# A change to a kernel

A Trainium2 kernel in raw Bass. Each change is traced through the code before it is run; then its result is given, and at the end why.

## The inputs

From the reference program:

~~~python
D_MODEL = 1024
BATCH = 1
SEQ = 1024
DEPTH = 1
DEC_BATCH = 8
DEC_SEQ = 1
PAST_LEN = 1024
PAGE_SIZE = 128
GROUPS = ((128, 1), (512, 4), (2048, 16))
N_GROUPS = 3
HD_A = 64
H_G = D_MODEL // 256
A_QKV = N_GROUPS * 3 * H_G * HD_A
A_OUT = H_G * HD_A
Q_BLOCK = 128
ATTN_SCALE = HD_A ** -0.5
N_BUCKETS = 32
REL_MAX_DIST = 2048
HB = D_MODEL // 128
DK = 128
DV = 128
B_QK = HB * DK
B_V = HB * DV
CONV_W = 4
CONV_DIM = 2 * B_QK + B_V
CHUNK = 64
N_IN = A_QKV + CONV_DIM + B_V + 2 * HB + 2 * D_MODEL
SPLIT_IDX = [A_QKV, A_QKV + CONV_DIM, A_QKV + CONV_DIM + B_V, A_QKV + CONV_DIM + B_V + HB,
             A_QKV + CONV_DIM + B_V + 2 * HB, A_QKV + CONV_DIM + B_V + 2 * HB + D_MODEL]
D_FF = -(-8 * D_MODEL // (3 * 256)) * 256
EPS = 1e-6
kernel_name = "hybrid_dilated_attn_gated_deltanet_decode_step"
_drawn_inputs = setup_inputs
def setup_inputs(seed: int = 0) -> dict:
    key = jax.random.key(seed)
    ks = jax.random.split(key, 22)
    f32 = jnp.float32
    nrm = lambda k, shape: jax.random.normal(k, shape, f32)
    lens = [min(w, PAST_LEN) for (w, _) in GROUPS]
    dt = jnp.exp(jax.random.uniform(ks[12], (DEPTH, HB), f32, math.log(1e-3), math.log(1e-1)))
    return {
        'x_prompt': nrm(ks[0], (BATCH, SEQ, D_MODEL)),
        'x_sample': nrm(ks[1], (DEC_BATCH, DEC_SEQ, D_MODEL)),
        'cache_kv_w128': nrm(ks[2], (DEPTH, DEC_BATCH, lens[0], 2, H_G, HD_A)),
        'cache_kv_w512': nrm(ks[3], (DEPTH, DEC_BATCH, lens[1], 2, H_G, HD_A)),
        'cache_kv_w2048': nrm(ks[4], (DEPTH, DEC_BATCH, lens[2], 2, H_G, HD_A)),
        'state_delta': 0.1 * nrm(ks[5], (DEPTH, DEC_BATCH, HB, DK, DV)),
        'state_conv': nrm(ks[6], (DEPTH, DEC_BATCH, CONV_W - 1, CONV_DIM)),
        'rel_bias': 0.5 * nrm(ks[7], (N_BUCKETS, N_GROUPS * H_G)),
        'norm_pre_mix': 1.0 + 0.02 * nrm(ks[8], (DEPTH, D_MODEL)),
        'w_in': nrm(ks[9], (DEPTH, D_MODEL, N_IN)) * D_MODEL ** -0.5,
        'conv_w': nrm(ks[10], (DEPTH, CONV_W, CONV_DIM)) * CONV_W ** -0.5,
        'a_log': jnp.log(jax.random.uniform(ks[11], (DEPTH, HB), f32, 1.0, 16.0)),
        'dt_bias': dt + jnp.log(-jnp.expm1(-dt)),
        'norm_delta': 1.0 + 0.02 * nrm(ks[13], (DEPTH, DV)),
        'w_branch_a': nrm(ks[14], (DEPTH, A_OUT, D_MODEL)) * A_OUT ** -0.5,
        'w_branch_b': nrm(ks[15], (DEPTH, B_V, D_MODEL)) * B_V ** -0.5,
        'w_out': nrm(ks[16], (DEPTH, D_MODEL, D_MODEL)) * D_MODEL ** -0.5,
        'norm_post_mix': 1.0 + 0.02 * nrm(ks[17], (DEPTH, D_MODEL)),
        'norm_pre_ffn': 1.0 + 0.02 * nrm(ks[18], (DEPTH, D_MODEL)),
        'w_ffn_in': nrm(ks[19], (DEPTH, D_MODEL, 2 * D_FF)) * D_MODEL ** -0.5,
        'w_ffn_out': nrm(ks[20], (DEPTH, D_FF, D_MODEL)) * D_FF ** -0.5,
        'norm_post_ffn': 1.0 + 0.02 * nrm(ks[21], (DEPTH, D_MODEL)),
    }
def setup_inputs(seed=0):
    import zlib
    import numpy as np
    out = dict(_drawn_inputs(seed))
    spreads = {}
    factors = {'norm_delta': 3.446, 'norm_post_mix': 3.485, 'norm_pre_ffn': 3.508, 'norm_post_ffn': 4.752}
    for name, (base, spread) in spreads.items():
        noise = np.random.default_rng([zlib.crc32(name.encode()), seed]).standard_normal(out[name].shape)
        drawn = base * np.exp(spread * noise) if base else spread * noise
        out[name] = __import__('jax').numpy.asarray(drawn.astype(out[name].dtype))
    for name, factor in factors.items():
        out[name] = (out[name] * factor).astype(out[name].dtype)
    return out
~~~

## The kernel

This version passes the check below. Parts that the changes do not touch are left out, as marked.

~~~python
import math
from contextlib import ExitStack
import concourse.bass as bass
from concourse import mybir
FP = mybir.dt.float32
FR = mybir.dt.float32r
ACT = mybir.ActivationFunctionType
ALU = mybir.AluOpType
AX = mybir.AxisListType
P = 128
D = 1024
L = 1024
NS = 8
NT = L // P
T = L + NS
KT = D // P
NG, HA, HD = 3, 4, 64
HB, DK = 8, 128
# ... lines 19 to 47 left out
def sums(per_slot):
    return [sum(per_slot[:p + 1]) for p in range(len(per_slot))]
def build(nc, a, o):
    ctx = ExitStack()
    with ctx:
        n_names = [0]
        def sb(stack, name, shape, dt=FP):
            return stack.enter_context(nc.sbuf_tensor(name, shape, dt))
        def right(stack, name, shape, dt=FP):
            return stack.enter_context(nc.sbuf_tensor(name, shape, dt, side="right"))
        def pb(stack, name):
            return stack.enter_context(nc.psum_tensor(name, [P, 512], FP))
# ... lines 60 to 93 left out
        def norm_block(row_tile, weight, memory, loads_first, loads_beside, loads_last, bias_wide, bias_products, bias_copies,
                       beta_act, beta_dve):
            rows, normed, sq, wrow = memory
            loaded = [ev("loaded"), ev("loaded")]
# ... lines 98 to 100 left out
            hi_done = [ev("hi", 2), ev("hi", 2)]
# ... lines 102 to 113 left out
            def nothing(*_):
                pass
            def nothing(*_):
                pass
            def load(sp, i, j, n, t):
                sp.wait_ge(made[j].sem, made[j].at(i, 0))
                sp.dma_start(rows[j][:n], row_tile(t)).then_inc(loaded[j].sem, 16)
            def stats(act, i, j, n, t):
                act.wait_ge(loaded[j].sem, i * 16 + 16)
# ... lines 123 to 132 left out
                nc.scalar.activation(stat[:n, j, 2:3], stat[:n, j, 1:2], ACT.Exp,
                                     scale=-0.5).then_inc(squared[j].sem, 1)
            def split_hi(act, i, j, n, t):
                for half in range(2):
                    act.wait_ge(turned[j].sem, turned[j].at(i, half + 1))
                    src = banks[2 * j + half][:].rearrange("p (k c) -> p k c", k=4)[:, :, :n]
                    nc.scalar.activation(
                        xT_hi[:, 4 * half:4 * half + 4, bass.ds(t * P, n)], src,
                        ACT.Copy).then_inc(hi_done[j].sem, 1)
# ... lines 142 to 146 left out
            def split(v, i, j, n, t):
                for half in range(2):
                    v.wait_ge(hi_done[j].sem, hi_done[j].at(i, half + 1))
# ... lines 150 to 227 left out
        def beta_decay_steps(s):
            raw = sb(s, "ba_raw", [P, KT, 16]); hi = sb(s, "ba_hi", [P, KT, 16], FR)
# ... lines 230 to 239 left out
            def load(sp):
                with nc.allow_non_contiguous_dma(reason="16 columns"):
                    sp.dma_start(raw[:], w_in[:, :, BA0:BA0 + 16]).then_inc(ld, 16)
# ... lines 243 to 267 left out
            def act_split(act):
                act.wait_ge(ld, 64)
                split_weights_hi(act, hi[:], raw[:]).then_inc(sp_hi, 1)
                nc.scalar.activation(ea[:], par[:, 0], ACT.Exp).then_inc(ac, 1)
            def act_first(act):
                for g in range(3):
                    act.wait_ge(pj, g + 1)
                    nc.scalar.activation(ch[:, g * G3:(g + 1) * G3], banks[g][:16, :G3], ACT.Copy).then_inc(evac, 1)
            def act_second(act):
# ... lines 277 to 285 left out
                nc.scalar.activation(eg_s[:].rearrange("p n h b -> p (n h b)"), banks[4][:, 2 * HB * NT:2 * HB * NT + 2 * HB * NS], ACT.Copy).then_inc(ac, 1)
                act.wait_ge(ac, 6)
                nc.scalar.activation(eg_s[:, 0], eg_s[:, 0], ACT.Exp).then_inc(ac, 1)
            def dve_split(v):
                v.wait_ge(sp_hi, 1)
                split_lo(v, lo[:], raw[:], hi[:]).then_inc(sp_lo, 1)
                nc.vector.memset(x[:], 0.0).then_inc(dv, 1)
            def dve_second(v):
# ... lines 294 to 322 left out
                part = [banks[4][:, 64 * i:64 * i + 64].rearrange("p (h c) -> p h c", h=HB) for i in range(2)]
                nc.vector.tensor_copy(stage_g[:, 1], part[0]).then_inc(dv, 1)
                nc.vector.tensor_copy(gls[:], part[1]).then_inc(dv, 1)
# ... lines 326 to 355 left out
        def bias_steps(s, res):
# ... lines 357 to 359 left out
            def load(act):
# ... lines 361 to 385 left out
        def attention_block(used, begun, hd, hd_keys, hd_rest):
            with ExitStack() as s:
# ... lines 388 to 442 left out
                def first_loads(sp):
                    for half, loaded in ((slice(0, 4), kv_first), (slice(4, KT), kv_ld)):
                        sp.dma_start(kv_raw[:, half], w_in[:, half, Q:Q + KV]).then_inc(loaded, 16)
# ... lines 446 to 456 left out
                def inc(ins, name):
                    ins.then_inc(E[name].sem, 1)
# ... lines 459 to 499 left out
                def head_read_out(act, n):
# ... lines 501 to 505 left out
                    nc.scalar.activation(pre[m - 2][:, 3 + g * G3:3 + (g + 1) * G3], banks[early_bank[n % 2]][:, :G3],
                                         ACT.Copy).then_inc(evac[g].sem, 1)
# ... lines 508 to 523 left out
                def _(sp):
                    def load(g, part):
# ... lines 526 to 682 left out
                def _(act):
# ... lines 684 to 722 left out
                    def tile(g, t, fill):
# ... lines 724 to 742 left out
                        if g == AHEAD and t == NT - 1:
                            for m in range(1):
                                act.wait_ge(evac[2].sem, evac[2].at(0, m + 3))
                                nc.scalar.activation(conv_new[:, m * HB:m * HB + 1], pre[m][:, L:L + 3 + NS].unsqueeze(1),
                                                     ACT.Copy).then_inc(cn.sem, 1)
# ... lines 748 to 753 left out
                    nc.scalar.activation(kv_hi[:, :4], kv_raw[:, :4], ACT.Copy).then_inc(kv_half, 1)
                    act.wait_ge(kv_ld, 16)
                    inc(nc.scalar.activation(kv_hi[:, 4:], kv_raw[:, 4:], ACT.Copy), "kv_hi")
# ... lines 757 to 822 left out
        class Chain:
            def __init__(self, eng, sem_):
                self.eng, self.sem, self.n, self.marks = eng, sem_, 0, {}
            def step(self, ins, mark=None):
                self.n += 1
                ins.then_inc(self.sem, 1)
# ... lines 829 to 833 left out
        def pair_block(name, turns, nk_a, rhs_a, rhs_b, w_a, w_b, gates, out_scr, prelude, used, last_y, after):
            next_weights, next_rows, next_w0_hi, next_w0_lo, next_hi, next_lo = after
            nk = nk_a + KT
            with ExitStack() as s, nc.Block() as block:
                raw = [sb(s, f"{name}_raw{j}", [P, nk, P]) for j in range(2)]
                hi = [sb(s, f"{name}_hi{j}", [P, nk, P], FR) for j in range(2)]
# ... lines 840 to 844 left out
                loaded = [sem("p_loaded") for _ in range(2)]; gate_in = [sem("p_gates") for _ in range(2)]
                hi_done = [sem("p_hi") for _ in range(2)]; lo_done = [sem("p_lo") for _ in range(2)]
# ... lines 847 to 868 left out
                def _(sp):
                    with sp.Fori(0, turns // 2) as i:
                        for j in range(2):
                            n = 2 * i + j
                            sp.wait_ge(lo_done[j], 1 + i)
                            sp.dma_start(raw[j][:, :nk_a], w_a(n)).then_inc(loaded[j], 16)
                            sp.dma_start(raw[j][:, nk_a:], w_b(n)).then_inc(loaded[j], 16)
# ... lines 876 to 890 left out
                def _(pe):
# ... lines 892 to 898 left out
                    with pe.Fori(0, turns // 2) as i:
                        for j in range(2):
                            n = 2 * i + j
                            pe.wait_ge(lo_done[j], 1 + i + 1)
                            for c in range(3):
                                pe.wait_ge(drained[c], 1 + n)
                                for k in range(KT):
                                    passes(banks[3 + c][:, :G3], hi[j][:, nk_a + k], lo[j][:, nk_a + k],
                                           rhs_b[0][:, k, cs[c]], rhs_b[1][:, k, cs[c]], k == 0, k == KT - 1)
                                pe.wait_ge(a_lo, 3)
                                for k in range(nk_a):
                                    last = passes(banks[c][:, :G3], hi[j][:, k], lo[j][:, k], rhs_a[0][:, k, cs[c]],
                                                  rhs_a[1][:, k, cs[c]], k == 0, k == nk_a - 1)
                                last.then_inc(group[c] if c < 2 else tile_done[j], 1)
                def act_split(act, i, j):
                    act.wait_ge(tile_done[j], 1 + i)
                    act.wait_ge(loaded[j], 32 * i + 32)
                    nc.scalar.activation(hi[j][:], raw[j][:], ACT.Copy).then_inc(hi_done[j], 1)
                def act_join(act, i, j):
                    if not gates:
                        act.wait_ge(joined[j], 1 + i)
                        for c in range(3):
                            group_done(act, i, j, c)
                            nc.scalar.activation(ta[j][:, cs[c]], banks[c][:, :G3], ACT.Tanh, scale=0.5
# ... lines 923 to 941 left out
                def dve_split(v, i, j):
                    v.wait_ge(hi_done[j], i + 1)
                    split_lo(v, lo[j][:], raw[j][:], hi[j][:]).then_inc(lo_done[j], 1)
# ... lines 945 to 986 left out
                        next_lo(v)
                    turns_of(v, dve_split, dve_join, beside)
            return stored[1], 16 + 16 * (turns // 2)
        def ffn_block(w_gate, w_up, first_hi, first_lo, raw, sums, after):
# ... lines 991 to 997 stand in the diff
                lo = first_lo, sb(s, "f_lo1", [P, 7, 4, P], FR)
                plus, minus = sb(s, "f_plus", [P, P], FR), sb(s, "f_minus", [P, P], FR)
                u2 = [sb(s, f"f_u{p}", [P, Q]) for p in range(2)]; c22 = [sb(s, f"f_c22{p}", [P, Q]) for p in range(2)]
                c12 = [sb(s, f"f_c12{p}", [P, Q]) for p in range(2)]; c21 = [sb(s, f"f_c21{p}", [P, Q]) for p in range(2)]
# ... lines 1002 to 1004 left out
                loaded, summed, hi_done, lo_done = sem("f_ld"), sem("f_sum"), sem("f_hi"), sem("f_lo")
# ... lines 1006 to 1043 left out
                def sums_act(act, n):
                    for m, (bank, _, _, (dst, _)) in enumerate(sums_of_x(n)):
                        act.wait_ge(t_sum, 4 * n + m + 1)
                        nc.scalar.activation(dst, bank, ACT.Copy).then_inc(t_hid, 1)
                def sums_dve(v, n):
                    for m, (bank, _, _, (h, dst)) in enumerate(sums_of_x(n)):
                        v.wait_ge(t_hid, 4 * n + m + 1)
                        nc.vector.tensor_tensor(dst, bank, h.bitcast(FP), ALU.subtract).then_inc(t_lod, 1)
                @block.sync
                def _(sp):
                    with sp.Fori(0, turns) as n:
                        sp.wait_ge(lo_done, 3 + 3 * n)
                        sp.dma_start(raw[:, 0], w_gate(n)).then_inc(loaded, 16)
                        sp.dma_start(raw[:, 1], w_up(n)).then_inc(loaded, 16)
# ... lines 1058 to 1061 left out
                def _(pe):
                    start(pe, 3, *second)
                    sums_pe(pe)
                    def product(bank, a, j, x_hi, x_lo, opens):
                        for k in range(4):
                            nc.tensor.matmul(bank, lo[j][:, a, k], x_hi[:, k], start=opens and k == 0, stop=False,
                                             skip_group_check=True)
                            nc.tensor.matmul(bank, hi[j][:, a, k], x_lo[:, k], start=False, stop=False,
                                             skip_group_check=True)
                            last = nc.tensor.matmul(bank, hi[j][:, a, k], x_hi[:, k], start=False, stop=k == 3,
                                                    skip_group_check=True)
                        return last
                    def run(n, j, more):
                        pe.wait_ge(lo_done, 3 + 3 * n + 3)
                        for p in range(2):
# ... lines 1077 to 1080 left out
                            product(bank_c[p], S1, j, xT_hi[:, up, c2[p]], xT_lo[:, up, c2[p]], True)
                            pe.wait_ge(drained[p], 3 * n + 2)
                            product(bank_d[p], S3, j, t_hi[:, 1, :, q], t_lo[:, 1, :, q], True)
                            pe.wait_ge(drained[p], 3 * n + 3)
                            product(bank_a[p], A11, j, xT_hi[:, up, c1[p]], xT_lo[:, up, c1[p]], True
# ... lines 1086 to 1093 left out
                            product(bank_a[p], A12, j, xT_hi[:, down, c1[p]], xT_lo[:, down, c1[p]], False
                                    ).then_inc(second[p], 1)
                    parity(pe, run)
                @block.scalar
# ... lines 1098 to 1111 stand in the diff
                        nc.scalar.activation(c22[p][:], bank_c[p], ACT.Copy).then_inc(copied[p], 1)
                    def run(n, j, more):
                        copies(n, 0)
                        if more:
                            act.wait_ge(second[1], 3 * n + 3)
                            prepare(n + 1, 1 - j)
# ... lines 1118 to 1121 left out
                        for p in range(2):
                            act.wait_ge(drained[p], 3 + 3 * n + 2)
                            nc.scalar.activation(t2[p][:], c12[p][:], ACT.Tanh, scale=0.5).then_inc(tanh_done[p], 1)
                            act.wait_ge(second[p], 3 + 3 * n + 3)
                            nc.scalar.activation(t1[p][:], bank_a[p], ACT.Tanh, scale=0.5).then_inc(tanh_done[p], 1)
                        act.wait_ge(joined, 4 * n + 4)
# ... lines 1128 to 1138 stand in the diff
                def _(v):
                    start(v, 3, lo_done, *drained)
                    def add(n):
                        v.wait_ge(loaded, 32 * n + 32)
                        a11, a12, a21, a22 = raw[:, 0, :4], raw[:, 0, 4:], raw[:, 1, :4], raw[:, 1, 4:]
                        nc.vector.tensor_tensor(sums[:, 0], a21, a22, ALU.add).then_inc(summed, 1)
                        v.wait_ge(summed, 4 * n + 1)
                        nc.vector.tensor_tensor(a21, a21, a11, ALU.subtract).then_inc(summed, 1)
                        nc.vector.tensor_tensor(sums[:, 1], sums[:, 0], a11, ALU.subtract).then_inc(summed, 1)
                        v.wait_ge(summed, 4 * n + 3)
                        nc.vector.tensor_tensor(sums[:, 2], a12, sums[:, 1], ALU.subtract).then_inc(summed, 1)
                    def low(n, j, part):
                        v.wait_ge(hi_done, 3 * n + part + 1)
                        blocks = (slice(A11, S1), slice(S1, S3), slice(S3, 7))[part]
                        h, dst = hi[j][:, blocks].bitcast(FP), lo[j][:, blocks]
                        if part == 1:
                            ins = nc.vector.tensor_tensor(dst, sums[:], h, ALU.subtract)
                        else:
                            x = raw[:, part // 2].rearrange("p (h k) c -> p h k c", h=2)
                            if part == 0:
                                ins = nc.vector.tensor_tensor(dst, x, h, ALU.subtract)
                            else:
                                ins = nc.vector.scalar_tensor_tensor(dst, x, -1.0, h, ALU.mult, ALU.subtract)
                        ins.then_inc(lo_done, 1)
# ... lines 1163 to 1187 left out
                    def run(n, j, more):
                        combine(n, 0)
                        if more:
                            add(n + 1)
                            low(n + 1, 1 - j, 0)
                            low(n + 1, 1 - j, 1)
                        else:
                            next_lo(v)
                        combine(n, 1)
                        if more:
# ... lines 1198 to 1210 stand in the diff
            src = src_scr.rearrange("k p t -> p k t")
            wv = weight.rearrange("(k p) n -> p k n", p=P)
            w_ld, st_ld = [sem("o_wld") for _ in range(SLOTS)], [sem("o_stld") for _ in range(2)]
            hi_d, lo_d = [sem("o_hi") for _ in range(2)], [sem("o_lo") for _ in range(2)]
            half = [slice(0, 512), slice(512, D)]
            def load_weights(sp, m):
                sp.dma_start(w_raw[m % SLOTS][:], wv[:, m]).then_inc(w_ld[m % SLOTS], 16)
            def load_rows(sp, n):
                q, t = n // NT, n % NT
                sp.dma_start(st_raw[n % 2][:], src[:, q * KC:(q + 1) * KC, t * P:(t + 1) * P]).then_inc(st_ld[n % 2], 16)
            def first_loads(sp):
                load_rows(sp, 0)
                load_rows(sp, 1)
                for m in range(SLOTS):
                    load_weights(sp, m)
            def rows_hi(act, n, dst):
                act.wait_ge(st_ld[n % 2], 16 * (n // 2 + 1))
                nc.scalar.activation(dst[:], st_raw[n % 2][:], ACT.Copy).then_inc(hi_d[n % 2], 1)
            def rows_lo(v, n, hi, dst):
                v.wait_ge(hi_d[n % 2], n // 2 + 1)
                split_lo(v, dst[:], st_raw[n % 2][:], hi[:]).then_inc(lo_d[n % 2], 1)
            def run():
                with ExitStack() as s, nc.Block() as block:
                    w_hi, w_lo = sb(s, "o_wh", [P, KC, D], FR), sb(s, "o_wl", [P, KC, D], FR)
                    st_hi, st_lo = ([st0[n], sb(s, "o_s" + x, [P, KC, P], FR)] for n, x in enumerate("hl"))
                    s_raw, s_two = sb(s, "o_sraw", [P, FT, NS]), sb(s, "o_stwo", [P, FT, 2 * NS], FR)
                    part = sb(s, "o_part", [P, NT, D])
# ... lines 1238 to 1243 left out
                    w_hid, w_lod = sem("o_whi"), sem("o_wlo")
                    prod, drained = [sem("o_prod") for _ in range(2)], [sem("o_drained") for _ in range(2)]
                    summed, weighted = [sem("o_summed") for _ in range(2)], [sem("o_weighted") for _ in range(2)]
# ... lines 1247 to 1249 left out
                    s_hid, s_lod, s_k, s_copied, s_total = (sem("o_s" + x) for x in ("hi", "lo", "k", "copied", "total"))
                    s_y, s_made, s_out = sem("o_sy"), sem("o_smade"), sem("o_sout")
                    @block.sync
                    def _(sp):
                        def weights(m):
                            sp.wait_ge(w_lod, m - SLOTS + 1)
                            load_weights(sp, m)
# ... lines 1257 to 1259 left out
                        def residual(t):
                            if t >= 2:
                                sp.wait_ge(made[t % 2], 2 * (t // 2))
                            sp.dma_start(xr[t % 2][:], resid(t)).then_inc(x_ld[t % 2], 16)
# ... lines 1264 to 1267 left out
                        for m in range(SLOTS, KC):
# ... lines 1269 to 1277 left out
                        for m in range(KC, KC + SLOTS):
# ... lines 1279 to 1281 left out
                        residual(0)
                        residual(1)
                        for m in range(KC + SLOTS, FT):
# ... lines 1285 to 1287 left out
                        for t in range(2, NT):
                            residual(t)
# ... lines 1290 to 1301 left out
                    def _(pe):
                        def ready(q, t):
                            n = q * NT + t
                            pe.wait_ge(lo_d[n % 2], n // 2 + 1)
                            if q == 1 and t >= 2:
                                pe.wait_ge(summed[t % 2], 2 * (t // 2))
                            elif n >= 2:
                                pe.wait_ge(drained[n % 2], n // 2)
                        def tile_k(t, k, h):
# ... lines 1311 to 1325 stand in the diff
                                for k in range(KC):
                                    last = tile_k(t, k, h)
                                last.then_inc(prod[t % 2], 1)
                        def samples(q):
                            if q == 0:
                                pe.wait_ge(s_lod, 1)
                            for k in range(KC):
                                for h in range(2):
                                    bank, x = banks[4 + h][:2 * NS, :], s_two[:, q * KC + k]
                                    nc.tensor.matmul(bank, x, w_lo[:, k, half[h]], start=q == 0 and k == 0, stop=False)
                                    last = nc.tensor.matmul(bank, x, w_hi[:, k, half[h]], start=False,
                                                            stop=q == 1 and k == KC - 1)
# ... lines 1338 to 1355 left out
                    def _(act):
                        nc.scalar.preload_act_table_set("natural_log_exp_and_others")
                        def split_weights(m):
                            act.wait_ge(w_ld[m % SLOTS], 16 * (m // SLOTS + 1))
                            if m >= KC:
                                act.wait_ge(s_k, m - KC + 1)
                            split_weights_hi(act, w_hi[:, m % KC], w_raw[m % SLOTS][:]).then_inc(w_hid, 1)
                        def stage(n):
                            if n >= 2:
                                act.wait_ge(prod[n % 2], 2 * (n // 2))
                            rows_hi(act, n, st_hi[n % 2])
                        def keep(t):
                            for h in range(2):
                                act.wait_ge(prod[t % 2], 2 * (t // 2) + h + 1)
                                last = nc.scalar.activation(part[:, t, half[h]], banks[2 * (t % 2) + h][:], ACT.Copy)
                            last.then_inc(drained[t % 2], 1)
                        def scale(t):
                            j = t % 2
                            for h in range(2):
                                act.wait_ge(summed[j], 2 * (t // 2) + h + 1)
# ... lines 1376 to 1378 left out
                                if h == 0:
                                    nc.scalar.activation(stat[:, j, 2:3], stat[:, j, 0:1], ACT.Identity, scale=1.0 / D,
                                                         bias=eps[:]).then_inc(stats[j], 1)
                                    act.wait_ge(stats[j], 5 * (t // 2) + 2)
                            nc.scalar.activation(stat[:, j, 3:4], stat[:, j, 1:2], ACT.Ln, scale=1.0 / D,
                                                 bias=stat[:, j, 2:3]).then_inc(stats[j], 1)
                            act.wait_ge(stats[j], 5 * (t // 2) + 4)
                            nc.scalar.activation(stat[:, j, 3:4], stat[:, j, 3:4], ACT.Exp, scale=-0.5
                                                 ).then_inc(stats[j], 1)
                        def samples_copied():
                            act.wait_ge(s_k, 2 * KC)
                            for h in range(2):
                                nc.scalar.activation(y16[:, half[h]], banks[4 + h][:2 * NS, :], ACT.Copy).then_inc(s_copied, 1)
                        def samples_scale():
# ... lines 1393 to 1395 left out
                            act.wait_ge(stats[2], 1)
                            nc.scalar.activation(stat[:NS, 2, 1:2], stat[:NS, 2, 0:1], ACT.Ln, scale=1.0 / D,
                                                 bias=eps[:NS]).then_inc(stats[2], 1)
                            act.wait_ge(stats[2], 2)
# ... lines 1400 to 1407 stand in the diff
                        for t in range(NT):
                            stage(t + 2)
                            keep(t)
                        for m in range(KC, FT):
                            split_weights(m)
                        act.wait_ge(eps_set, 1)
                        for t in range(NT):
                            if t + 2 < NT:
                                stage(NT + t + 2)
                            if t == 1:
                                samples_copied()
                            scale(t)
# ... lines 1420 to 1422 left out
                    def _(v):
                        def split_weights(m):
                            v.wait_ge(w_hid, m + 1)
                            split_lo(v, w_lo[:, m % KC], w_raw[m % SLOTS][:], w_hi[:, m % KC]).then_inc(w_lod, 1)
                        def stage(n):
                            rows_lo(v, n, st_hi[n % 2], st_lo[n % 2])
                        def finish(t):
                            j, n = t % 2, t // 2
                            for h in range(2):
                                x = y[j][:, half[h]]
                                v.wait_ge(prod[j], NT + 2 * n + h + 1)
                                if n:
                                    v.wait_ge(stored[j], 32 * n)
                                nc.vector.tensor_tensor(x, banks[2 * j + h][:], part[:, t, half[h]], ALU.add
                                                        ).then_inc(summed[j], 1)
                                v.wait_ge(summed[j], 2 * n + h + 1)
# ... lines 1439 to 1452 left out
                        def samples_made():
                            v.wait_ge(stats[2], 3)
                            nc.vector.scalar_tensor_tensor(ys[:NS], ys[:NS], stat[:NS, 2, 2:3], wrow[:NS], ALU.mult, ALU.mult
                                                           ).then_inc(s_made, 1)
                            v.wait_ge(s_made, 1)
# ... lines 1458 to 1465 stand in the diff
                        for t in range(NT):
                            stage(t + 2)
                        for m in range(KC, FT):
                            split_weights(m)
                        v.wait_ge(const, 16)
                        v.wait_ge(s_const, 48)
                        for t in range(NT):
                            if t + 2 < NT:
                                stage(NT + t + 2)
# ... lines 1475 to 1480 left out
        def row_start(name, weight, src_scr, w_raw, w0, st_raw, st_hi, st_lo):
            w_ld = [sem("r_wld") for _ in range(4)]; w_hid, w_lod = sem("r_whi"), sem("r_wlo")
# ... lines 1483 to 1495 left out
            def w0_lo(v):
                v.wait_ge(w_hid, 1)
                split_lo(v, w0[1][:], w_raw[0][:, 0], w0[0][:]).then_inc(w_lod, 1)
            def rows_hi(act):
                for j in range(2):
                    act.wait_ge(st_ld[j], 16)
                    nc.scalar.activation(st_hi[j][:, :KT - 1], st_raw[j][:, :KT - 1], ACT.Copy).then_inc(hi_first, 1)
# ... lines 1503 to 1506 left out
            return (w_ld, w_hid, w_lod, st_ld, lo_first), (weights, rows, w0_hi, w0_lo, rows_hi, rows_lo)
        def row_block(name, src_scr, nk, chunks, weight, norm_w, resid, out, next_norm, w_raw, w0, st_raw, st_hi, st_lo,
                      last_y, y_stored, sems):
            w_ld, w_hid, w_lod, st_ld, lo_first = sems
# ... lines 1511 to 1513 left out
            with ExitStack() as s, nc.Block() as block:
# ... lines 1515 to 1517 left out
                part = sb(s, f"{name}_part", [P, NT + 1, D]) if chunks > 1 else None
# ... lines 1519 to 1523 left out
                prod = [sem("r_prod") for _ in range(2)]; drained = [sem("r_drained") for _ in range(2)]
# ... lines 1525 to 1537 left out
                def nothing(*_):
                    pass
                def tiles_of(eng, q, stage, weights, finish, turn_in=nothing):
                    stage(eng, q, 0, 0, P)
# ... lines 1542 to 1561 stand in the diff
                    turn_in(eng, i, 0, P)
                    turn_in(eng, i, 1, P)
                    turn_in(eng, i + 1, 0, NS)
                def use(q, i, j):
                    return q * USES[j] + i
                @block.sync
                def _(sp):
                    def load(sp, q, i, j, n):
                        sp.wait_ge(lo_d[j], 1 + use(q, i, j))
                        if isinstance(i, int) and i == 1 and j == 0:
                            sp.wait_ge(*y_stored)
# ... lines 1573 to 1581 stand in the diff
                            if m < slots:
                                continue
                            sp.wait_ge(w_lod, m - slots + 1)
                            sp.dma_start(w_raw[m % slots][:], wv[:, q * kc + n * kp:q * kc + (n + 1) * kp]
                                         ).then_inc(w_ld[m % slots], 16)
                        if q == 0:
                            sp.dma_start(wrow[:], norm_w.partition_broadcast(P)).then_inc(const, 16)
                        if next_norm is not None:
# ... lines 1590 to 1596 stand in the diff
                        pe.wait_ge(lo_d[j], 1 + use(q, i, j) + 1)
                        pe.wait_ge(drained[j], 1 + use(q, i, j))
                        for half in range(2):
                            for k in range(kc):
# ... lines 1601 to 1603 left out
                        last.then_inc(prod[j], 1)
                    def first_two(pe, q):
# ... lines 1606 to 1608 left out
                        for k in range(kc):
                            pe.wait_ge(w_lod, q * pieces + k // kp + 1)
# ... lines 1611 to 1613 left out
                            for j in range(2):
# ... lines 1615 to 1618 left out
                                if k == kc - 1:
                                    last.then_inc(prod[j], 1)
# ... lines 1621 to 1629 left out
                    start(pe, 1, *prod)
# ... lines 1631 to 1643 left out
                def _(act):
# ... lines 1645 to 1650 left out
                    def stage(act, q, i, j, n):
                        if isinstance(i, int) and i == 0:
                            nc.scalar.activation(st_hi[j][:, KT - 1], last_y[:, j * P:(j + 1) * P], ACT.Copy
                                                 ).then_inc(hi_d[j], 1)
                            return
                        act.wait_ge(st_ld[j], 16 * use(q, i, j) + 16)
                        act.wait_ge(prod[j], 1 + use(q, i, j))
                        nc.scalar.activation(st_hi[j][:, :, :n], st_raw[j][:, :, :n], ACT.Copy).then_inc(hi_d[j], 1)
                    def finish(act, q, i, j, n):
                        t = 2 * i + j
                        if chunks == 1 or q < chunks - 1:
                            act.wait_ge(prod[j], 1 + use(q, i, j) + 1)
# ... lines 1663 to 1666 left out
                            for half in range(2):
                                c = slice(half * 512, half * 512 + 512)
                                dst = y[j][:n, c] if chunks == 1 else part[:n, bass.ds(t, 1), c].rearrange("p o c -> p (o c)")
                                last = nc.scalar.activation(dst, banks[2 * j + half][:n, :], ACT.Copy)
                            last.then_inc(drained[j], 1)
                        if q == chunks - 1:
# ... lines 1673 to 1678 left out
                            nc.scalar.activation(stat[:n, j, 1:2], stat[:n, j, 0:1], ACT.Ln, scale=1.0 / D,
                                                 bias=stat[:n, j, 3:4]).then_inc(stats[j], 1)
                            act.wait_ge(stats[j], 1 + 3 * i + 2)
                            nc.scalar.activation(stat[:n, j, 2:3], stat[:n, j, 1:2], ACT.Exp,
                                                 scale=-0.5).then_inc(stats[j], 1)
                            act.wait_ge(normed[j], 1 + 2 * i + 2)
                            act.dma_start(out(t), y[j][:n]).then_inc(stored[j], 16)
                            if next_norm is not None:
# ... lines 1687 to 1689 left out
                                nc.scalar.activation(next_stat[:n, j, 1:2], next_stat[:n, j, 0:1], ACT.Ln,
                                                     scale=1.0 / D, bias=stat[:n, j, 3:4]).then_inc(next_stats[j], 1)
                                act.wait_ge(next_stats[j], 3 * i + 2)
                                nc.scalar.activation(next_stat[:n, j, 2:3], next_stat[:n, j, 1:2], ACT.Exp,
                                                     scale=-0.5).then_inc(next_stats[j], 1)
                    def turn_in(act, i, j, n):
# ... lines 1696 to 1698 left out
                        for half in range(2):
                            src = banks[4 + 2 * j + half][:].rearrange("p (k c) -> p k c", k=4)[:, :, :n]
                            nc.scalar.activation(xT_hi[:, 4 * half:4 * half + 4, bass.ds((2 * i + j) * P, n)], src,
                                                 ACT.Copy).then_inc(next_hi[j], 1)
                    def split_weights(act, q):
                        for n in range(pieces):
                            m = q * pieces + n
                            if m == 0:
                                continue
                            act.wait_ge(w_ld[m % slots], 16 * (m // slots + 1))
                            split_weights_hi(act, w_hi[m][:], w_raw[m % slots][:, 0]).then_inc(w_hid, 1)
                    for q in range(chunks):
                        tiles_of(act, q, stage, split_weights, finish, turn_in)
# ... lines 1712 to 1714 left out
                def _(v):
# ... lines 1716 to 1721 left out
                    def stage(v, q, i, j, n):
                        v.wait_ge(hi_d[j], use(q, i, j) + 1)
                        if isinstance(i, int) and i == 0:
                            split_lo(v, st_lo[j][:, KT - 1], last_y[:, j * P:(j + 1) * P], st_hi[j][:, KT - 1]
                                     ).then_inc(lo_d[j], 1)
                            return
                        split_lo(v, st_lo[j][:, :, :n], st_raw[j][:, :, :n], st_hi[j][:, :, :n]).then_inc(lo_d[j], 1)
                    def finish(v, q, i, j, n):
# ... lines 1730 to 1732 left out
                        if chunks > 1:
                            v.wait_ge(prod[j], 1 + use(q, i, j) + 1)
                            v.wait_ge(stored[j], 16 + 16 * i)
                            for half in range(2):
                                c = slice(half * 512, half * 512 + 512)
                                last = nc.vector.tensor_tensor(
                                    y[j][:n, c], banks[2 * j + half][:n, :],
                                    part[:n, bass.ds(t, 1), c].rearrange("p o c -> p (o c)"), ALU.add)
# ... lines 1741 to 1748 left out
                        if next_norm is not None:
                            v.wait_ge(normed[j], 1 + 2 * i + 2)
                            v.wait_ge(w_lod, pieces)
# ... lines 1752 to 1766 left out
                    def split_weights(v, q):
                        for n in range(pieces):
                            m = q * pieces + n
                            if m == 0:
                                continue
                            v.wait_ge(w_hid, m + 1)
                            split_lo(v, w_lo[m][:], w_raw[m % slots][:, 0], w_hi[m][:]).then_inc(w_lod, 1)
                    for q in range(chunks):
                        tiles_of(v, q, stage, split_weights, finish, turn_in)
# ... lines 1776 to 1815 left out
        def sample_attention(s, v_c, k_c, vec, ten, exped):
# ... lines 1817 to 1836 left out
            def load(sp, stage):
                def rows(g, part):
                    name, every = names[g]
                    return a[name][0].rearrange("b r s h d -> r b s (h d)")[::every, :, part]
                if stage == 0:
                    sp.dma_start(k_c[2][KEY_ROWS[2]], rows(2, 0)).then_inc(k_ld[2], 16)
                elif stage == 1:
# ... lines 1844 to 1933 left out
            def scores(v, g):
# ... lines 1935 to 1937 left out
                for n in range(4):
                    part = k_c[g][k, 2 * n:2 * n + 2]
# ... lines 1940 to 1987 left out
        def merge_steps(s, vec, exped, f):
# ... lines 1989 to 1993 left out
            def load(sp):
# ... lines 1995 to 2048 left out
        def heads_block(used):
# ... lines 2050 to 2141 left out
            def inc(ins, name):
                ins.then_inc(E[name].sem, 1)
# ... lines 2144 to 2174 left out
            def project_act(act, h, prev):
                kind, first, end, more = bounds(h)
                def hi(h, m):
# ... lines 2178 to 2710 left out
            with nc.Block() as block:
                @block.sync
                def _(sp):
                    def load(h, prev, recur=False):
# ... lines 2715 to 2883 left out
def shape_constants():
# ... lines 2885 to 2889 left out
    sums = np.stack([i <= j, np.ones((P, P), bool)])
# ... lines 2891 to 2900 left out
        step, last = (2, HD - 1) if g == 2 else (1, P)
# ... lines 2902 to 2937 left out
~~~

## The check

Each version is built for the chip and then run in the instruction-level simulator with its race detector on. The run must end, and the outputs must be finite and agree with the reference within bounds. A version can fail by a data race, a semaphore race, a deadlock, NaN or inf, wrong values, a read of memory that it has not written, or a refusal by the build. The simulator fills memory that was never written with NaN and refuses most reads of bytes that still belong to an earlier tile.

## Change 1, to the kernel above

~~~diff
--- before.py
+++ after.py
@@ -991,7 +991,7 @@
             (next_loads, next_hi, next_lo) = after
             turns, H, Q = FT, T // 2, T // 4
             A11, A12, S1, S2, S4, S3, N22 = range(7)
-            BEFORE = 5
+            FIRST_AT = 3
             with ExitStack() as s, nc.Block() as block:
                 t_hi = sb(s, "f_thi", [P, 3, 4, H], FR); t_lo = sb(s, "f_tlo", [P, 3, 4, H], FR)
                 hi = first_hi, sb(s, "f_hi1", [P, 7, 4, P], FR)
@@ -1098,14 +1098,21 @@
                 def _(act):
                     nc.scalar.preload_act_table(ACT.Tanh)
                     start(act, 16, stored)
+                    def prepare_part(n, j, part):
+                        if part == 0:
+                            act.wait_ge(loaded, 32 * n + 32)
+                            ins = nc.scalar.activation(hi[j][:, A11:S1], raw[:, 0].rearrange("p (h k) c -> p h k c", h=2),
+                                                       ACT.Copy)
+                        elif part == 1:
+                            act.wait_ge(summed, 4 * n + 4)
+                            ins = nc.scalar.activation(hi[j][:, S1:S3], sums[:], ACT.Copy)
+                        else:
+                            ins = nc.scalar.activation(hi[j][:, S3:], raw[:, 1].rearrange("p (h k) c -> p h k c", h=2),
+                                                       ACT.Copy, scale=-1.0)
+                        ins.then_inc(hi_done, 1)
                     def prepare(n, j):
-                        act.wait_ge(loaded, 32 * n + 32)
-                        nc.scalar.activation(hi[j][:, A11:S1], raw[:, 0].rearrange("p (h k) c -> p h k c", h=2), ACT.Copy
-                                             ).then_inc(hi_done, 1)
-                        act.wait_ge(summed, 4 * n + 4)
-                        nc.scalar.activation(hi[j][:, S1:S3], sums[:], ACT.Copy).then_inc(hi_done, 1)
-                        nc.scalar.activation(hi[j][:, S3:], raw[:, 1].rearrange("p (h k) c -> p h k c", h=2), ACT.Copy,
-                                             scale=-1.0).then_inc(hi_done, 1)
+                        for part in range(3):
+                            prepare_part(n, j, part)
                     def copies(n, p):
                         act.wait_ge(first[p], n + 1)
                         nc.scalar.activation(u2[p][:], bank_a[p], ACT.Copy).then_inc(copied[p], 1)
@@ -1128,11 +1135,10 @@
                         act.dma_start(act_scr[bass.ds(n, 1)].rearrange("o p t -> (o p) t"), y[:]).then_inc(stored, 16)
                     nc.scalar.activation(plus[:], ident[:], ACT.Copy).then_inc(signs, 1)
                     nc.scalar.activation(minus[:], ident[:], ACT.Copy, scale=-1.0).then_inc(signs, 1)
-                    for n in range(BEFORE):
+                    for n in range(8):
                         sums_act(act, n)
-                    prepare(0, 0)
-                    for n in range(BEFORE, 8):
-                        sums_act(act, n)
+                        if FIRST_AT <= n < FIRST_AT + 3:
+                            prepare_part(0, 0, n - FIRST_AT)
                     parity(act, run)
                     act.wait_ge(stored, 16 + 16 * turns)
                 @block.vector
@@ -1198,13 +1204,12 @@
                             low(n + 1, 1 - j, 2)
                         finish(n, 0)
                         finish(n, 1)
-                    for n in range(BEFORE):
+                    for n in range(8):
                         sums_dve(v, n)
-                    add(0)
-                    for part in range(3):
-                        low(0, 0, part)
-                    for n in range(BEFORE, 8):
-                        sums_dve(v, n)
+                        if n == FIRST_AT:
+                            add(0)
+                        if FIRST_AT < n <= FIRST_AT + 3:
+                            low(0, 0, n - FIRST_AT - 1)
                     parity(v, run)
         def last_rows(src_scr, weight, norm_w, resid, resid_s, out, out_s, w_raw, st_raw, st0):
             KC, CHUNKS, SLOTS = FT // 2, 2, 4
@@ -1311,15 +1316,15 @@
                             return passes(banks[2 * (t % 2) + h][:], st_hi[t % 2][:, k], st_lo[t % 2][:, k],
                                           w_hi[:, k, half[h]], w_lo[:, k, half[h]], k == 0, k == KC - 1)
                         def first_two(q):
-                            ready(q, 0)
-                            ready(q, 1)
-                            for k in range(KC):
-                                pe.wait_ge(w_lod, q * KC + k + 1)
-                                for t in range(2):
-                                    for h in range(2):
-                                        last = tile_k(t, k, h)
-                                        if k == KC - 1:
-                                            last.then_inc(prod[t], 1)
+                            for t, k in ((0, 0), (0, 1), (1, 0), (1, 1), *((t, k) for k in range(2, KC) for t in range(2))):
+                                if k == 0:
+                                    ready(q, t)
+                                if t == 0:
+                                    pe.wait_ge(w_lod, q * KC + k + 1)
+                                for h in range(2):
+                                    last = tile_k(t, k, h)
+                                    if k == KC - 1:
+                                        last.then_inc(prod[t], 1)
                         def tile(q, t):
                             ready(q, t)
                             for h in range(2):
@@ -1400,8 +1405,9 @@
                             nc.scalar.activation(stat[:NS, 2, 2:3], stat[:NS, 2, 1:2], ACT.Exp, scale=-0.5
                                                  ).then_inc(stats[2], 1)
                         split_weights(0)
+                        split_weights(1)
                         stage(1)
-                        for m in range(1, KC):
+                        for m in range(2, KC):
                             split_weights(m)
                         act.wait_ge(s_ld, 16)
                         split_weights_hi(act, s_two[:, :, :NS], s_raw[:]).then_inc(s_hid, 1)
@@ -1458,8 +1464,9 @@
                             nc.vector.tensor_tensor(ys[:NS], ys[:NS], xs8[:NS], ALU.add).then_inc(s_made, 1)
                         nc.vector.memset(eps[:], EPS).then_inc(eps_set, 1)
                         split_weights(0)
+                        split_weights(1)
                         stage(1)
-                        for m in range(1, KC):
+                        for m in range(2, KC):
                             split_weights(m)
                         v.wait_ge(s_hid, 1)
                         split_lo(v, s_two[:, :, NS:], s_raw[:], s_two[:, :, :NS]).then_inc(s_lod, 1)
@@ -1542,20 +1549,20 @@
                     stage(eng, q, 0, 1, P)
                     weights(eng, q)
                     stage(eng, q, 1, 0, P)
+                    stage(eng, q, 1, 1, P)
                     finish(eng, q, 0, 0, P)
                     finish(eng, q, 0, 1, P)
                     with eng.Fori(1, NT // 2 - 1) as i:
-                        stage(eng, q, i, 1, P)
+                        stage(eng, q, i + 1, 0, P)
                         finish(eng, q, i, 0, P)
                         turn_in(eng, i - 1, 0, P)
-                        stage(eng, q, i + 1, 0, P)
+                        stage(eng, q, i + 1, 1, P)
                         finish(eng, q, i, 1, P)
                         turn_in(eng, i - 1, 1, P)
                     i = NT // 2 - 1
-                    stage(eng, q, i, 1, P)
+                    stage(eng, q, i + 1, 0, NS)
                     finish(eng, q, i, 0, P)
                     turn_in(eng, i - 1, 0, P)
-                    stage(eng, q, i + 1, 0, NS)
                     finish(eng, q, i, 1, P)
                     turn_in(eng, i - 1, 1, P)
                     finish(eng, q, i + 1, 0, NS)
@@ -1573,9 +1580,15 @@
                         if not (isinstance(i, int) and i == 0):
                             sp.dma_start(st_raw[j][:, :, :n], src[:, q * kc:(q + 1) * kc, bass.ds((2 * i + j) * P, n)]
                                          ).then_inc(st_ld[j], 16)
+                        if isinstance(i, int) and i == 0:
+                            residual(sp, q, i, j, n)
+                    def residual(sp, q, i, j, n):
                         if q == chunks - 1:
                             sp.wait_ge(normed[j], 1 + 2 * i)
                             sp.dma_start(xr[j][:n], resid(2 * i + j)).then_inc(xld[j], 16)
+                    def later_residual(sp, q, i, j, n):
+                        if not (isinstance(i, int) and i == 0):
+                            residual(sp, q, i, j, n)
                     def load_weights(sp, q):
                         for n in range(pieces):
                             m = q * pieces + n
@@ -1590,7 +1603,7 @@
                             sp.wait_ge(w_lod, pieces)
                             sp.dma_start(next_w[:, 0], next_norm.partition_broadcast(P)).then_inc(next_const, 16)
                     for q in range(chunks):
-                        tiles_of(sp, q, load, load_weights, nothing)
+                        tiles_of(sp, q, load, load_weights, later_residual)
                 @block.tensor
                 def _(pe):
                     def product(pe, q, i, j, n):
~~~

### Trace

1. Inventory in diff order.
 - ffn_block constant: `BEFORE = 5` goes, `FIRST_AT = 3` comes.
 - ffn ACT: `prepare` is cut into `prepare_part`. It touches hi[j], raw, sums, loaded, summed and hi_done.
 - ffn ACT and DVE prologues: the parts of turn 0 are interleaved with `sums_act` and `sums_dve` (t_sum, t_hid, t_lod, hi_done, lo_done).
 - last_rows PE `first_two`: new (t, k) order over banks 0 to 3, with w_lod, lo_d, drained and prod.
 - last_rows ACT and DVE: `split_weights(1)` goes before `stage(1)` (w_hid, w_lod, hi_d, lo_d).
 - row_block `tiles_of`: stages run one turn further ahead of finishes (st_raw, st_hi, st_lo, st_ld, hi_d, lo_d, prod, drained).
 - row_block SP: the residual load leaves `load` for `later_residual` (xr, xld, normed).

2. ffn `prepare`. Does the split alter what later turns do? `for part in range(3): prepare_part(n, j, part)` gives loaded 32n+32, hi A11:S1, summed 4n+4, hi S1:S3, then hi S3:, each with one hi_done. These are the same operands and increments in the same order. Part 2 has no wait of its own, but its read of raw[:, 1] follows the summed wait of part 1 on the same engine. That wait covers DVE's in-place rewrite of a21. Closed.

3. ffn prologue. Can ACT and DVE lock each other?
 - ACT: sums 0-3, part 0, sums 4, part 1, sums 5, part 2, sums 6, sums 7.
 - DVE: sums 0-3, add(0), sums 4, low 0, sums 5, low 1, sums 6, low 2, sums 7.
 - DVE sums_dve(3) needs t_hid 16, which ACT gives before part 0. add(0) needs loaded 32 and its own summed values 1 and 3, so nothing from ACT.
 - ACT part 0 needs loaded 32. The SP loop at n=0 waits lo_done >= 3, supplied by `start(v, 3, lo_done, ...)`.
 - DVE sums_dve(4) needs t_hid 20 from ACT sums 4, which follows part 0. low 0 needs hi_done 1, already given.
 - ACT part 1 needs summed 4 from add(0), which precedes sums_dve(4). DVE sums_dve(5) needs t_hid 24, after part 1. low 1 needs hi_done 2.
 - ACT part 2 follows sums 5. sums_dve(6) needs t_hid 28, after part 2. low 2 needs hi_done 3. sums 7 has no other engine's part in its way.
 If PE reuses a sum bank only after t_lod of the previous n, sums_act(5) needs sums_dve(4), which stands before low 0. sums_act(6) needs sums_dve(5), before low 1, and low 0 before it is already satisfied. No cycle.

4. ffn data. Can raw be overwritten while a part still reads it? The load for n=1 waits lo_done >= 6, reached only after low(0,0,2). That follows hi part 2 through hi_done 3 and follows part 1 through program order and low 1. PE `run` waits lo_done 3+3n+3 = 6 before reading hi[0] and lo[0]. The counts are as before. `sums` is written by add(0), read by ACT part 1 and DVE low 1, and rewritten by add(1) after loaded 64, which needs lo_done 6. Closed. Whether an omitted line still names `BEFORE` cannot be seen; every printed use is replaced.

5. `first_two` in last_rows. The sequence is (0,0), (0,1), (1,0), (1,1), (0,2), (1,2), and so on. Is every weight waited for before t=1 reads it? t=0 waits w_lod q*KC+k+1. (1,0) and (1,1) follow the wait for q*KC+2; for k >= 2 each t=1 follows the t=0 of its own k. `ready(q, 0)` comes before (0,0) and `ready(q, 1)` before (1,0). Per bank 2t+h the k order is still 0, 1, 2 to KC-1, with start only at k=0. Tile 0 has banks 0 and 1, tile 1 banks 2 and 3, so one group's opening does not clear the other's bits: the Trainium skill (PSUM) says a first matmul clears its whole bank on the written quadrants, and these are separate banks. prod[t] still gets two increments, at k=KC-1 for h=0 and h=1, in order.

6. last_rows, ACT and DVE order. Does anything now wait in a ring? ACT: split 0, split 1, stage(1). split 1 needs w_ld[1] 16, issued by `first_loads` with all four slots. DVE split 1 needs w_hid 2, then stage(1) needs hi_d[1] 1. PE needs w_lod 1, w_lod 2, then lo_d[1] 1: the same order. An SP wait such as w_lod >= 1 for slot 0, or lo_d[1] >= 1 before a row load, rests on nothing still unloaded. In chunk 1, ready(1,1) needs lo_d[1] 5 and drained[1] 4. stage(9) and keep(7) both precede the ACT chunk-1 splits. m>=KC splits wait s_k, an unchanged condition. Closed.

7. `tiles_of` coverage. New stages: (0,0), (0,1), (1,0), (1,1); the loop at i=1 gives (2,0), (2,1); i=2 gives (3,0), (3,1); the tail gives (4,0) with NS. That is all nine, once each and in slot order. Finishes and turn_ins keep their order.

8. Can a stage overwrite st_hi/st_lo that PE still reads, or wait for a product that cannot run?
 - stage(1,1) on ACT waits prod[1] >= 2: first_two, which needs only stage 0, weights and the initial drained values. Finish(0,0) is not needed.
 - Loop i=1: stage(2,0) waits prod[0] >= 3, product (1,0). That needs lo of (1,0), already staged, and drained[0] >= 2, from finish(0,0) before the loop.
 - stage(2,1) waits prod[1] >= 3, product (1,1), needing drained[1] >= 2 from finish(0,1).
 - i=2: stage(3,0) waits 4, product (2,0), needing finish(1,0), done in trip 1. stage(3,1) is alike with finish(1,1).
 - Tail: stage(4,0) waits prod[0] >= 5, product (3,0), needing finish(2,0) from trip 2.
 PE's own sequence is omitted at 1631-1643. Stage (i+1, j) waits for the very product that finish(i, j) waits for next, so for one chunk its product wait adds nothing to what finish(i, j) itself needs; its st_ld wait is a further requirement, on SP's row load. DVE `stage` waits hi_d, so its st_lo write follows the same product. No overwrite and no cycle.

9. SP order in row_block, where the suspicion is sharpest: could a residual wait hold back a row load that the finish needs?
 - SP: load(0,0), residual(0,0), load(0,1), residual(0,1), weights, load(1,0), load(1,1).
 - i=1: load(2,0) waits lo_d[0] 3, from stage(1,0). residual(1,0) waits normed[0] 3, from finish(0,0); that finish needs xr(0,0), already issued. load(2,1) waits lo_d[1] 3, from stage(1,1). residual(1,1) waits normed[1] 3, from finish(0,1).
 - Compute at i=1: stage(2,0) needs load(2,0); finish(1,0) needs residual(1,0); stage(2,1) needs load(2,1); finish(1,1) needs residual(1,1). This is the SP order exactly.
 - i=2: lo_d[0] 4, normed[0] 5, lo_d[1] 4, normed[1] 5, from stage(2,0), finish(1,0), stage(2,1), finish(1,1).
 - Tail: load(4,0) waits lo_d[0] 5; residuals (3,0), (3,1), (4,0) wait normed 7, 7, 9. The 9 comes from finish(3,0), before finish(4,0).
 No ring.

10. SP data. st_raw[j] is reloaded only after the prior lo, which follows the prior hi. xr[j] is reloaded after both normed increments of its last user. Two DMAs sharing a semaphore in flight would be the hazard the Trainium skill (DMA) warns of. Here st_ld[j] has one load out, since the next waits lo_d, and xld[j] has one, since the next waits normed. load(1,1) follows the `y_stored` wait of load(1,0) on SP. `later_residual` has the five arguments that `finish` is called with and skips i=0, which `load` already served, so xld counts stay.

11. Weighing. No new buffer, bank or operand form appears, so space and legality do not move. Riskiest is the stage of tile (i+1, 1) before finish(i, 1): its overwrite of st_hi is closed by `act.wait_ge(prod[j], 1 + use(q, i, j))`, and its load by SP's matching order. What remains is the omitted PE loop and any unseen use of `BEFORE`. The printed code forecasts a pass.

Verdict before the run: it passes the check (chance of passing: 90 in 100).

### Result

The version passed the check. It also gave the right result on a Trainium2 chip.

## Why change 1 passed

A near version deadlocked:

~~~text
DeadlockException: Deadlock detected!
simulate(): machine quiescent with 41 timeline(s) still parked — deadlock:
  core 0 I-14131: parked on SemWait { wait: SyncWait { sync_type: semaphore, id: 103, ant_name: Some("r_norm_221"), wait_mode: sem_ge_imm, wait_value: Some(3), wait_reg: None }, receive_overhead_ns: 0 }
  core 0 I-14305: parked on SemWait { wait: SyncWait { sync_type: semaphore, id: 161, ant_name: Some("r_drained_216"), wait_mode: sem_ge_reg, wait_value: None, wait_reg: Some("PE_tmp_14302") }, receive_overhead_ns: 29 }
~~~

From that version to this one:

~~~diff
--- before.py
+++ after.py
@@ -1581,7 +1581,13 @@
                             sp.dma_start(st_raw[j][:, :, :n], src[:, q * kc:(q + 1) * kc, bass.ds((2 * i + j) * P, n)]
                                          ).then_inc(st_ld[j], 16)
+                        if isinstance(i, int) and i == 0:
+                            residual(sp, q, i, j, n)
+                    def residual(sp, q, i, j, n):
                         if q == chunks - 1:
                             sp.wait_ge(normed[j], 1 + 2 * i)
                             sp.dma_start(xr[j][:n], resid(2 * i + j)).then_inc(xld[j], 16)
+                    def later_residual(sp, q, i, j, n):
+                        if not (isinstance(i, int) and i == 0):
+                            residual(sp, q, i, j, n)
                     def load_weights(sp, q):
                         for n in range(pieces):
@@ -1598,5 +1604,5 @@
                             sp.dma_start(next_w[:, 0], next_norm.partition_broadcast(P)).then_inc(next_const, 16)
                     for q in range(chunks):
-                        tiles_of(sp, q, load, load_weights, nothing)
+                        tiles_of(sp, q, load, load_weights, later_residual)
                 @block.tensor
                 def _(pe):
~~~

The easiest place to break is the new `tiles_of` order: `stage(eng, q, 1, 1, P)` now stands before `finish(eng, q, 0, 0, P)`. SP walks the same order. In the near version `load` still ended with `sp.wait_ge(normed[j], 1 + 2 * i)` and the residual DMA behind it. Its load of tile (1,0) therefore waited for `normed[0]` 3, the immediate 3 printed for `r_norm_221`.

In a last chunk that value needs `finish` of (0,0). ACT and DVE place it after `stage` of (1,1), and that stage needs the row DMA SP had not issued. Because nothing was drained, the parked `r_drained_216` wait is likely PE's product of tile (1,0). The message does not name the pair; the ring follows from the code.

Here `load` calls `residual` only for i == 0, where `normed` 1 is asked. `later_residual` sits in the finish position, so the row load of (1,1) goes out before SP asks for `normed[0]` 3. In trip i=1 SP issues row (2,0), residual (1,0), row (2,1), residual (1,1), matching the stages and finishes.

Overwrites stay closed: `act.wait_ge(prod[j], 1 + use(q, i, j))` holds each stage until the previous product from that buffer is done, and `sp.wait_ge(lo_d[j], 1 + use(q, i, j))` guards `st_raw`.

The trace in hindsight. The forecast was right. Step 9 decided it, by asking whether a residual wait could hold back a row load and matching SP's order with the compute order; the near run confirms that this was the sharp risk. Step 1 is false in "stages run one turn further ahead": they run one tile further, since `stage` of (1,0) already preceded `finish` of (0,0) and only (1,1) joins it. Recounting `normed` 3, 5, 7, 9 and `lo_d` 3, 4, 5 agrees with the code. Step 8 rested partly on the omitted PE sequence, step 3 on a guess about bank reuse, and step 4 left any unseen use of `BEFORE` open. The pass settles those three doubts.

To carry over. When a stage is moved ahead of a finish in an order that the DMA queue's engine also walks, check every wait inside the load: one that a finish must meet has to come after the row loads of all stages placed before that finish.
